# A change to a kernel

A Trainium2 kernel in raw Bass. Each change is traced through the code before it is run; then its result is given, and at the end why.

## The inputs

From the reference program:

~~~python
D_MODEL = 2048
BATCH = 1
SEQ = 256
DEPTH = 2
CHUNK = 64
N_META = 16
N_MIXERS = 2
N_MLA = (DEPTH + N_MIXERS - 1) // N_MIXERS
N_LRU = DEPTH // N_MIXERS
MLA_HEADS = 16
Q_LORA = 512
KV_LORA = 512
QK_NOPE = 128
QK_ROPE = 64
V_HEAD = 128
ROPE_THETA = 10000.0
Q_BLOCK = 128
D_RNN = D_MODEL
RNN_BLOCKS = 16
RNN_BW = D_RNN // RNN_BLOCKS
CONV_W = 4
LRU_C = 8.0
D_FF = -(-8 * D_MODEL // (3 * 256)) * 256
RMS_EPS = 1e-6
NEG_BIG = -1e30
HEAD_DIM = 128
N_HEADS = D_MODEL // HEAD_DIM
MIX_WIDTH = N_HEADS * HEAD_DIM
A_HEADS = N_HEADS // 2
A_KV_HEADS = max(1, A_HEADS // 4)
A_GROUP = A_HEADS // A_KV_HEADS
A_Q = A_HEADS * HEAD_DIM
A_KV = A_KV_HEADS * HEAD_DIM
B_HEADS = N_HEADS - A_HEADS
B_QK_DIM = HEAD_DIM // 2
B_V_DIM = HEAD_DIM
B_QK2 = B_HEADS * 2 * B_QK_DIM
B_V = B_HEADS * B_V_DIM
GATE_EVEN = A_Q + B_V
IN_EVEN = A_Q + 2 * A_KV + 2 * B_QK2 + B_V + GATE_EVEN
C_HEADS = N_HEADS
C_WIDTH = C_HEADS * HEAD_DIM
C_PATTERNS = ((128, 1), (512, 4), (2048, 16))
def setup_inputs(seed=0):
    out = dict(first_inputs(seed))
    for name, value in second_inputs(seed + 1).items():
        if name != "x":
            out[name + "_2"] = value
    return out
def setup_inputs(seed=0):
    import zlib
    import numpy as np
    out = dict(_drawn_inputs(seed))
    spreads = {}
    factors = {'norm_mix': 3.775,
     'mla_q_norm': 8.0,
     'mla_kv_norm': 7.499,
     'lru_b_gate_a': 8.0,
     'lru_b_gate_x': 8.0,
     'ln_even_g_2': 4.332,
     'a_q_norm_g_2': 8.0,
     'a_k_norm_g_2': 8.0,
     'b_lambda_q1_2': 8.0,
     'b_lambda_k1_2': 8.0,
     'b_lambda_q2_2': 145.048,
     'b_lambda_k2_2': 81.912,
     'b_subln_g_2': 8.0,
     'ln_odd_g_2': 8.0,
     'final_norm_g_2': 22.292}
    for name, (base, spread) in spreads.items():
        noise = np.random.default_rng([zlib.crc32(name.encode()), seed]).standard_normal(out[name].shape)
        drawn = base * np.exp(spread * noise) if base else spread * noise
        out[name] = __import__('jax').numpy.asarray(drawn.astype(out[name].dtype))
    for name, factor in factors.items():
        out[name] = (out[name] * factor).astype(out[name].dtype)
    return out
~~~

## The kernel

This version passes the check below. Parts that the changes do not touch are left out, as marked.

~~~python
import math
from contextlib import ExitStack
import numpy as np
import concourse.bass as bass
from concourse import mybir
T = 272
M0 = 16
NT = 256
KD = 16
FT = 44
PARTS = [(0, 16), (16, 16), (32, 12)]
NRAW, NW, U = 3, 3, 2048
# ... lines 13 to 66 left out
class Plan:
# ... lines 68 to 93 left out
    def step(self, *s):
        self.steps.append(s)
    def after(self, k, fn):
        self.later.setdefault(self.unit + k, []).append(fn)
    def inside(self, k, block, fn):
        self.within.setdefault(self.unit + k, []).append((block, fn))
# ... lines 100 to 138 left out
        before = self.open.get(which)
# ... lines 140 to 147 left out
def make_plan():
# ... lines 149 to 227 left out
    p.inside(0, 10, lambda: rows_of("mix0", None, 0, 2048.0))
# ... lines 229 to 275 left out
    for q in range(8):
# ... lines 277 to 307 left out
        else:
# ... lines 309 to 311 left out
            p.inside(3, 2, lambda b=b: pv(b))
# ... lines 313 to 362 left out
    def ffn(l, t0, stage, finish, R):
        done = None
        turn = 0
        last = {}
        for pi, (f0, nf) in enumerate(PARTS):
            for j in range(f0 // 2, (f0 + nf) // 2):
# ... lines 369 to 371 left out
                if t0:
                    buffers = (2 * (turn % 2), 2 * (turn % 2) + 1)
                    halves(g, (0, 1, 2, 3), buffers, [last[turn % 2]] if turn > 1 else [])
# ... lines 375 to 378 left out
                p.step("gu_out", l, j, g, 2 * j - f0, turn % 2, last.get(turn % 2), done, t0, R)
                last[turn % 2] = ("hl", l, j)
                turn += 1
# ... lines 382 to 516 left out
    def rope2(name, buf, ready):
        p.mark("turned", "turned", name)
        p.step("rope2", name, buf, ready)
    def head_in(name, buf, g, gain, free):
        for i in range(2):
            p.mark("sqh", "sqh", name, i)
            p.step("head_in", name, buf, i, g, gain, now["tA"], free)
# ... lines 524 to 549 left out
    def t_step(hd, buf="TT2"):
# ... lines 551 to 553 left out
        if hd[1] < 8:
            p.mark("trh", "trh", hd)
            p.step("turn_split", hd, now[buf])
        else:
            p.step("turn", hd, buf, now[buf])
        now["E1"] = ("tr", hd)
    def even_planes(hd):
        p.mark("even planes", "even planes", hd)
        p.step("even_planes", hd)
        now["E1"] = ("even planes", hd)
    def even_weave(hd):
        p.mark("even woven", "even woven", hd)
        p.mark("trh", "trh", hd)
        p.mark("trl", "trl", hd)
        p.step("even_weave", hd, now["TT2"])
    def weave(hd):
        p.mark("woven", "woven", hd, 1)
        p.mark("woven low", "woven", hd, 0)
        p.mark("trh", "trh", hd)
        p.mark("trl", "trl", hd)
        p.step("weave", hd, now["TT2"])
    def v_step(hd, vj, gate, key, silu, vready):
# ... lines 576 to 578 left out
        now["TT2"] = now["v_done"] = ("pv", hd)
        p.step("weigh_split", hd, vj, ("trl", hd), vready)
        p.step("gated", hd, gate, silu, now["OT"])
        now[key] = ("out", "pv", hd)
        emit_o(hd, ("out", "pv", hd))
    def emit_o(hd, ready):
        p.mark("oh", "oh", hd)
        p.mark("ol", "ol", hd)
        p.at["y" + stage_[0], hd[1]] = p.at["ol", hd]
        p.step("emit", hd, ready, now["h_free"])
        now["OT"] = ("ol", hd)
    stage_ = ["e"]
    g = p.group(4, REGM[:2] + VT, "X", 0, "ln_even")
    p.close()
    head_in("kA", "kA", g, "ak", [ffn1])
    for i in range(2):
        p.mark("vh", "vh", g, i)
    p.step("vv_split", g, 2, [ffn1], ("RT", "even"))
    p.give("g", g, 2)
    p.give("g", g, 3)
    v_now = ("out", "g", g, 3)
    ka_in = ("out", "g", g, 1)
    def kA_1():
        roots("kA", ("sqh", "kA", 1), 1e-6, True, None)
        diagonals("kA")
        rope2("kA", "kA", ka_in)
    def kA_2():
        p.take("hsp", "kA")
        p.mark("hsp", "hsp", "kA")
        p.give("hsp", "kA")
        p.step("kA_scale")
        now["tA"] = ("hsp", "kA")
    p.after(0, kA_1)
    p.after(1, kA_2)
    kA_ready = ("out", "hsp", "kA")
    for q in range(4):
        g = p.group(4, REGM[0:2] + WIDE[2:4], "X")
        p.close()
        gb, key = ("gp", "Vp")[q % 2], "gA%d" % (q % 2)
        head_in(("qA", q), "q", g, "aq", done("q_done"))
        halves(g, (2, 3), (gb,), done(key))
        p.step("gate_out", gb, g)
        p.give("g", g, 2)
        p.give("g", g, 3)
        p.mark("silu", "silu", "A", q)
        p.step("gate_silu", gb, ("A", q), ("wide", g, 3))
        q_in = ("out", "g", g, 1)
        def q_step(q=q, q_in=q_in):
            roots(("qA", q), ("sqh", ("qA", q), 1), 1e-6, True, SCALE_A)
            p.mark("rt", "rows", q)
# ... lines 629 to 634 stand in the diff
            v_step(("e", 2 * q + j), q // 2, (gb, j), key, ("silu", "A", q), v_now)
        p.after(0, q_step)
        a, b = ("e", 2 * q), ("e", 2 * q + 1)
        if q == 0:
            p.inside(2, 1, lambda s=s: s(0))
# ... lines 640 to 649 stand in the diff
            hd = ("e", 8 + 2 * q + j)
            p.mark("bb", "bb", hd)
            p.step("bias", hd, 2.0 ** -(2 * q + j + 1), False, now["BB"])
            for m in range(2):
                E = ("E1", "E2")[m]
                soft((hd, m), E, "diff", (j, m), m, None, {"qk": [cur["q"]], "bb": ("bb", hd), "E": now[E],
                                                         "nm": now["nm%d" % m]})
                if m == 0:
                    p.step("normed", hd, (hd, 0), "E1", False, 0)
            p.mark("pp", "pp", hd)
            p.step("differ", hd)
            now["BB"] = now["E2"] = ("pp", hd)
        bufs = ("TT2", "TT3")
        def t_(j):
            t_step(("e", 8 + 2 * q + j), bufs[j])
        def v_(j):
            hd = ("e", 8 + 2 * q + j)
            p.take("pv", hd)
            p.mark("pv", "pv", hd)
            p.give("pv", hd)
            now[bufs[j]] = now["v_done"] = ("pv", hd)
            p.step("weigh_rows", hd, "Vp", j, bufs[j], cur["v"])
            p.step("o_raw", hd, j, now["OT"])
        def q_():
            p.mark("sqh", "sqh", ("o", q))
            p.step("o_square", q, now["tA"])
        def n1_():
            p.mark("ms", "ms", ("o", q))
            p.mark("root", "root", ("o", q))
            p.mark("rt", "rt", ("o", q))
            p.mark("on", "on", q)
            p.step("o_root", q)
        def n2_():
            p.take("ot", q)
            p.mark("ot", "ot", q)
            p.give("ot", q)
            now["tA"] = ("ot", q)
            p.step("o_norm", q, cur["silu"])
            now["g_done"] = ("out", "ot", q)
            for j in range(2):
                emit_o(("e", 8 + 2 * q + j), ("out", "ot", q))
        if q < 3:
            return {0: lambda: s_(0), 2: lambda: (t_(0), s_(1)), 4: lambda: (t_(1), v_(0)),
                    5: lambda: (v_(1), q_(), n1_()), 6: n2_}
        p.mid = lambda: (v_(1), q_())
        return {0: lambda: s_(0), 2: lambda: (t_(0), s_(1)), 4: lambda: (t_(1), v_(0)), 5: n1_, 6: n2_}
    def pair_products(name, sides, fresh=None):
        odd = name[0] == "C"
        g = p.group(4, WIDE, "X", 0, fresh)
        p.close()
        halves(g, (0, 1, 2, 3), ("q", "k"), done("q_done"))
# ... lines 701 to 729 left out
    p.inside(1, 1, p.mid)
# ... lines 731 to 738 left out
        def s(j, q=q, slopes=slopes):
            s_step(("o", 2 * q + j), j, "k", j, "bias", slopes[j], [cur["q"]])
        def v(j, q=q):
            v_step(("o", 2 * q + j), j, ("gp", j), "g_done", cur["silu"], cur["v"])
# ... lines 743 to 748 left out
    p.after(3, lambda: p.step("last_gain", ("planes", ("o", 15)), ("woven", ("o", 15), 1), ("woven", ("o", 15), 0)))
# ... lines 750 to 770 left out
def build_program(nc, A, out):
# ... lines 772 to 776 left out
    add, mult, sub, amax = ALU.add, ALU.mult, ALU.subtract, ALU.max
    plan = make_plan()
    with ExitStack() as ctx:
# ... lines 780 to 792 left out
        sqt = sb("sqt", 2 * T)
        acct = sb("acct", 2 * T)
        sml = sb("sml", 224)
        S = sb("S", 6144)
        P = sb("P", 2048, f32r)
# ... lines 798 to 806 left out
        XH, XL, HH, HL = X2[:, :, 0, :], X2[:, :, 1, :], H2[:, :, 0, :], H2[:, :, 1, :]
        XM = xm[:, :].rearrange("p (k n) -> p k n", n=48)
        ident, ones = cst[:, 0:128], cst[:, 128:256]
        R, RKV, RF, DG = (Rt[:, i * T:(i + 1) * T] for i in range(4))
        rows_out = {"R": R, "RKV": RKV, "RF": RF}
        sq = [sqt[:, 0:T], sqt[:, T:2 * T]]
        acc = [acct[:, 0:T], acct[:, T:2 * T]]
        def square_at(what, which, slot):
            if slot is None:
                return acc[which]
            return (sq + [RF])[what[1] % 4 - 1] if what[0] == "c" else sq[slot]
        RT, RTQ, RTK, RTF, RTH, RTX = (sml[:, 192 + 4 * i:196 + 4 * i] for i in range(6))
        root = {"RT": RT, "RTQ": RTQ, "RTK": RTK, "RTF": RTF}
        RTQA = sml[:, 216:220]
        ssq = sml[:, 220:224]
        eps6 = sml[:, 21:22]
        spc = sml[:, 3:19]
        spn = sml[:, 168:184]
        nlam = sml[:, 19:20]
        subg = sml[:, 20:21]
        nm = [sml[:, 24 + 4 * i:28 + 4 * i] for i in range(2)]
        den = [sml[:, 32 + 4 * i:36 + 4 * i] for i in range(2)]
        tmp16 = [sml[:, 48 + 16 * i:64 + 16 * i] for i in range(6)]
        gfe = sml[:, 152:168]
        lm = sml[0:64, :]
        cosM, sinM, mask = tab[:, 0:272], tab[:, 272:544], tab[:, 544:960]
        cosA, sinA, D, LC = tab[:, 0:256], tab[:, 256:512], tab[:, 512:1024], tab[:, 1024:1536]
        def pcol(name, i=0):
            return par[:, PCOL[name] + i:PCOL[name] + i + 1]
        def gain_of(g):
            return gfe[:, g[1]:g[1] + 1] if g[0] == "gfe" else pcol(*g)
        c_ = [S[:, i * T:(i + 1) * T] for i in range(8)]
        hsq = [S[:, 4 * T * q:4 * T * (q + 1)] for q in (2, 3, 4, 0)]
        qb = [[S[:, (3 * s + i) * T:(3 * s + i + 1) * T] for i in range(3)] for s in range(2)]
        o_k = 6 * T
        kb = [[S[:, o_k + (2 * s + i) * T:o_k + (2 * s + i + 1) * T] for i in range(2)] for s in range(2)]
        o_v = 10 * T
        vb = [[S[:, o_v + (3 * s + i) * 256:o_v + (3 * s + i + 1) * 256] for i in range(3)] for s in range(2)]
        o_r = o_v + 6 * 256
        kr = S[:, o_r:o_r + T]
        o_s = o_r + T
        Sm_ = [S[:, o_s:o_s + 432], S[:, o_s + 432:o_s + 864]]
        TT = S[:, o_s + 864:o_s + 864 + 656]
        gbuf = [S[:, i * 2 * T:(i + 1) * 2 * T] for i in range(4)]
        xbp = two(S[:, 0:552])
        xc, rr, ii, uu, aa = (two(S[:, 552 + 2 * T * i:552 + 2 * T * (i + 1)]) for i in range(5))
        yg = two(S[:, 3272:3784])
        hs = two(S[:, 3784:4328])
        gw = [S[:, 4328:4840], S[:, 4840:5352]]
        buf = {n: S[:, 512 * i:512 * (i + 1)] for i, n in enumerate(
# ... lines 857 to 863 stand in the diff
        def crossed_plane(hd, a):
            x = CROSSED[hd[1] % 2].bitcast(u16)[:, 512 * a:512 * a + 512]
            return x.rearrange("p (q k n) -> p k q n", q=2, k=2)
        def woven(a):
            return WOVEN.bitcast(u16).rearrange("p (k q n a) -> p a k q n", k=2, q=2, a=2)[:, a]
        TTH, TTL, VH, VL = (P[:, 512 * i:512 * (i + 1)] for i in range(4))
        tA, OT, BB, E1, E2 = buf["tA"], buf["OT"], buf["BB"], buf["E1"], buf["E2"]
        RO = R[:, M0:T]
        def wide_pairs(dst):
            return [yg] if dst == "yg" else [two(buf[x] if x in buf else gbuf[x][:, 0:2 * NT]) for x in dst]
        last_gain = [buf[x] for x in ("Vp", "kA", "vA", "E2")]
        last_h = [[ht[:, 4 * T * m + 512 * j:4 * T * m + 512 * j + 512] for m in range(4)] for j in range(2)]
        last_sq = [sqt[:, 0:512], acct[:, 0:512]]
        last_ss = [sml[:, 48 + 4 * j:52 + 4 * j] for j in range(2)]
        last_part, last_rt = ([sml[:, c + j:c + j + 1] for j in range(2)] for c in (56, 58))
        names = sorted(set(plan.value) | {f"bank{b}" for b in range(8)} | {"hi", "lo", "vec"})
        sems = {n: ctx.enter_context(nc.semaphore(f"s_{n}")) for n in names}
        s_raw = [ctx.enter_context(nc.semaphore(f"s_raw{i}")) for i in range(NRAW)]
        s_first = {(n, j): ctx.enter_context(nc.semaphore(f"s_first{n}_{j}")) for n in range(3) for j in range(pieces(n) - 1)}
        s_h = [ctx.enter_context(nc.semaphore(f"s_h{i}")) for i in range(len(H_PARTS))]
        s_gw = [ctx.enter_context(nc.semaphore(f"s_gw{i}")) for i in range(2)]
        s_par, s_cst, s_lam, s_tabA, s_tabB, s_gain, s_out = (
            ctx.enter_context(nc.semaphore(f"s_{n}")) for n in ("par", "cst", "lams", "tabA", "tabB", "last_gain", "out"))
        s_even_crossed = ctx.enter_context(nc.semaphore("s_even_crossed"))
        s_crossed = ctx.enter_context(nc.semaphore("s_crossed"))
        s_hi, s_lo, s_vec, s_unit, s_tile = (sems[n] for n in ("hi", "lo", "vec", "unit", "tile"))
        s_bank = [sems[f"bank{b}"] for b in range(8)]
        def when(*name):
            sem, value = plan.at[name]
            return sems[sem], value
        def arrived(n, j):
            if j < pieces(n) - 1:
                return s_first[n, j], 16
            return s_raw[n % NRAW], 16 * (n // NRAW + 1)
        def piece(n, j):
            size = SEQ[n][2] * SEQ[n][3] // pieces(n)
            at_raw, at_w = (n % NRAW) * U + j * size, (n % NW) * U + j * size
            return raw[:, at_raw:at_raw + size], WHt[:, at_w:at_w + size], WLt[:, at_w:at_w + size]
        def source(n, j=0):
            name, i, nk, nc_ = SEQ[n]
            size = nk * nc_ // pieces(n)
            return A[name][i][:, j * size:(j + 1) * size]
        block = ctx.enter_context(nc.Block())
        @block.sync
        def _(s):
            def load(n, j=0):
                s.dma_start(piece(n, j)[0], source(n, j)).then_inc(arrived(n, j)[0], 16)
            def load_h(i):
                k0, k1 = H_PARTS[i]
                s.dma_start(hx[:, KD + k0 * T:KD + k1 * T], A["h0"][:, KD + k0 * T:KD + k1 * T]).then_inc(s_h[i], 16)
# ... lines 914 to 965 left out
        def _(t):
            def own(*name):
                b, turn = plan.bank[name]
                if turn > 1:
                    t.wait_ge(s_bank[b], turn - 1)
# ... lines 971 to 1127 left out
            def soft(name, E, mode, arg, slot, rows, need):
                r0, r1 = 0, 128
                if mode == "diff":
                    j, m = arg
                    r0, r1 = 64 * m, 64 * m + 64
                    q, k = two(buf["q"])[r0:r1, j, :], two(buf["k"])[r0:r1, j, :]
                else:
                    j, b, kj = arg
                    q, k = two(buf["q"])[:, j, :], two(buf[b])[:, kj, :]
                bank = own("sc", name)
                for ready in need["qk"]:
                    t.wait_ge(*when(*ready))
                t.matmul(bank[:, 0:256], q[:, 0:128], k, start=True, stop=True)
                t.matmul(bank[:, 256:512], q[:, 128:256], k, start=True, stop=True).then_inc(sems["sc"], 1)
            def weigh_split(hd, vj, turned, vready):
                bank = own("pv", hd)
                t.wait_ge(*when(*turned))
                t.wait_ge(*when(*vready))
                o, at = bank[:, 0:256], slice(128 * vj, 128 * vj + 128)
                for i in range(2):
                    keys = slice(256 * i, 256 * i + 256)
                    vh, vl = two(VH)[:, i, at], two(VL)[:, i, at]
                    t.matmul(o, vh, TTH[:, keys], start=i == 0, stop=False)
                    t.matmul(o, vh, TTL[:, keys], start=False, stop=False)
                    m = t.matmul(o, vl, TTH[:, keys], start=False, stop=i == 1)
                m.then_inc(sems["pv"], 1)
            def turn(hd):
                bank = own("tr", hd)
                t.wait_ge(*when("pp", hd))
                for kt in range(2):
                    for qt in range(2):
                        m = t.transpose(bank[:, 256 * kt + 128 * qt:256 * kt + 128 * qt + 128],
                                        E1[:, 256 * qt + 128 * kt:256 * qt + 128 * kt + 128], ident)
                m.then_inc(sems["tr"], 1)
            def weigh_rows(hd, V, vj, b, vready):
                bank = own("pv", hd)
                t.wait_ge(*when("out", "tr", hd))
                t.wait_ge(*when(*vready))
                Vt = two(buf[V])
                for qt in range(2):
                    o = bank[:, 128 * qt:128 * qt + 128]
                    for kt in range(2):
                        m = t.matmul(o, buf[b][:, 256 * kt + 128 * qt:256 * kt + 128 * qt + 128],
                                     Vt[:, kt, 128 * vj:128 * vj + 128], start=kt == 0, stop=kt == 1)
                m.then_inc(sems["pv"], 1)
            def turn_out(q):
                bank = own("ot", q)
                t.wait_ge(*when("on", q))
                for i in range(4):
                    m = t.transpose(bank[:, 128 * i:128 * i + 128], tA[:, 128 * i:128 * i + 128], ident)
                m.then_inc(sems["ot"], 1)
            t.wait_ge(*when("warm"))
            for _ in range(3):
                t.matmul(PB[7][:, 0:512], sqt[:, 0:128], sqt[:, 0:512], start=True, stop=True)
            def attention(what, *a):
                if what == "row_stat":
                    row_stat(*a)
                elif what == "mla_pv":
# ... lines 1186 to 1193 stand in the diff
                if at in plan.moved:
                    continue
                if what == "unit":
                    unit(*a)
                elif what == "stat":
                    stat(*a)
                elif what == "under":
                    under()
                elif what == "row_stat":
                    row_stat(*a)
                elif what == "spread_end":
                    spread_end(*a)
                elif what == "mla_scores":
                    mla_scores(*a)
                elif what == "mla_transposes":
                    mla_transposes(*a)
                elif what == "mla_pv":
                    mla_pv(*a)
                elif what == "lam":
                    lam()
                elif what == "gates":
                    gates(*a)
                elif what == "roots":
                    roots(*a)
                elif what == "kA_scale":
                    head_spread()
                elif what == "o_norm":
                    turn_out(a[0])
                elif what == "weigh_rows":
                    weigh_rows(*a)
                elif what == "soft":
                    soft(*a)
                elif what in ("turn", "turn_split"):
                    turn(a[0])
                elif what == "weigh_split":
                    weigh_split(*a)
        @block.scalar
        def _(a):
            def split_high(n, j=0):
                if n < NU:
                    r, hi, _ = piece(n, j)
                    a.wait_ge(*arrived(n, j))
                    if n >= NW:
                        a.wait_ge(*when("unit", n - NW))
                    a.activation(hi, r, ACT.Copy).then_inc(s_hi, 1)
            def prologue():
                a.dma_start(hx[:, 0:KD + T], A["h0"][:, 0:KD + T]).then_inc(s_h[0], 16)
                a.wait_ge(*when("den"))
                a.activation(sml[:, 20:21], sml[:, 32:33], ACT.Identity)
                for i, (k0, k1) in enumerate(H_PARTS):
# ... lines 1244 to 1285 left out
            def meta_rows():
                a.wait_ge(*when("xh", "c", 7))
                a.activation(XM[:, :, 0:32], XH[:, 4:8, 0:32], ACT.Copy).then_inc(sems["xm"], 1)
# ... lines 1289 to 1295 left out
            def halves(g, tiles, dst, free):
                for k in free:
                    a.wait_ge(*when(*k))
                for at, i in enumerate(tiles):
                    b = plan.bank["g", g, i][0]
                    a.wait_ge(*when("tile", g, i))
                    a.activation(wide_pairs(dst)[at // 2][:, at % 2, :], PB[b][:, NT:2 * NT], ACT.Copy).then_inc(sems["half"], 1)
            def uq_out(q, g):
# ... lines 1304 to 1307 left out
                for i in range(2):
                    b = plan.bank["g", g, i][0]
                    a.wait_ge(*when("tile", g, i))
                    a.activation(qb[q % 2][i], PB[b][:, 0:T], ACT.Copy).then_inc(s_bank[b], 1)
            def v_out(q, g):
# ... lines 1313 to 1317 left out
                for i, (c0, n) in enumerate(KV_COLS):
                    b = plan.bank["g", g, 2 + i][0]
                    a.wait_ge(*when("tile", g, 2 + i))
                    if n == 16:
                        a.activation(vb[q % 2][i][0:16, :], PB[b][32:48, 0:256], ACT.Copy).then_inc(sems["vm"], 1)
                        continue
                    a.activation(vb[q % 2][i][0:n, :], PB[b][0:n, 0:256], ACT.Copy,
# ... lines 1325 to 1331 left out
            def mla_transposes(hd):
# ... lines 1333 to 1336 left out
                a.activation(TT[:, 0:384], PB[b][:, 0:384], ACT.Copy).then_inc(s_bank[b], 1)
            def mla_pv(hd):
                b = plan.bank["pv", hd][0]
                a.wait_ge(*when("pv", hd))
                a.activation(HH[:, hd, :], PB[b][:, 0:T], ACT.Copy).then_inc(sems["oh"], 1)
# ... lines 1342 to 1348 left out
            def gu_out(l, j, g, k, turn, before, down, t0, r):
                n = T - t0
                gg, u = two(gbuf[2 * turn][:, 0:2 * n]), two(gbuf[2 * turn + 1][:, 0:2 * n])
# ... lines 1352 to 1356 left out
                a.activation(HH[:, k:k + 2, t0:T], u, ACT.Copy).then_inc(sems["hh"], 1)
# ... lines 1358 to 1378 left out
                a.wait_ge(*when("uu", q))
                a.activation(uu, uu, ACT.Sqrt).then_inc(sems["su"], 1)
            def product(q, free):
                a.wait_ge(*when("yg", q))
                a.activation(yg, yg, ACT.Gelu_apprx_tanh).then_inc(sems["gelu"], 1)
                a.wait_ge(*when("gy", q))
                if q == 0:
                    a.wait_ge(*when(*free))
                a.activation(HH[:, 2 * q:2 * q + 2, M0:T], hs[:, :, M0:T], ACT.Copy).then_inc(sems["yh"], 1)
            def head_in(name, b, i, g, gain, tfree, free):
                bk = plan.bank["g", g, i][0]
                a.wait_ge(*when("tile", g, i))
                a.wait_ge(*when(*tfree))
                a.activation(tA[:, 256 * i:256 * i + 256], PB[bk][:, 0:NT], ACT.Square).then_inc(sems["sqh"], 1)
            def vv_out(V, g, at, free, ready):
                a.wait_ge(*when(*ready))
                for k in free:
                    a.wait_ge(*when(*k))
                for j in range(2):
                    b = plan.bank["g", g, at + j][0]
                    a.wait_ge(*when("tile", g, at + j))
                    a.activation(two(buf[V])[:, j, :], PB[b][:, 0:256], ACT.Copy, scale=RT[:, j:j + 1]).then_inc(s_bank[b], 1)
            def vv_split(g, at, free, ready):
                a.wait_ge(*when(*ready))
                for k in free:
                    a.wait_ge(*when(*k))
                for j in range(2):
                    b = plan.bank["g", g, at + j][0]
                    a.wait_ge(*when("tile", g, at + j))
                    a.activation(two(VH)[:, j, :], PB[b][:, 0:256], ACT.Copy, scale=RT[:, j:j + 1]).then_inc(sems["vh"], 1)
            def turn_split(hd, before):
                bk = plan.bank["tr", hd][0]
                a.wait_ge(*when("tr", hd))
                a.wait_ge(*when(*before))
                a.activation(TTH, PB[bk][:, :], ACT.Copy).then_inc(sems["trh"], 1)
            def even_planes(hd):
                a.wait_ge(*when("pp", hd))
                if hd[1]:
                    a.wait_ge(s_even_crossed, 16 * hd[1])
                a.activation(EVEN_PLANES.bitcast(u16).rearrange("p (a n) -> p a n", a=2), halfwords(E1),
                             ACT.Copy).then_inc(sems["even planes"], 1)
            def even_cross(hd):
                a.wait_ge(*when("even planes", hd))
                if hd[1]:
                    a.wait_ge(*when("even woven", ("e", hd[1] - 1)))
                x = EVEN_CROSSED.bitcast(u16).rearrange("p (g n) -> p g n", n=128)
                a.dma_start(x, EVEN_PLANES.bitcast(u16), transpose=True).then_inc(s_even_crossed, 16)
            def even_weave(hd, free):
                a.wait_ge(s_even_crossed, 16 * (hd[1] + 1))
                if hd[1]:
# ... lines 1429 to 1439 stand in the diff
                    a.wait_ge(*when("pv", ("e", 15)))
                if hd[1] >= 2:
                    for i in range(2):
                        a.wait_ge(*when("woven", ("o", hd[1] - 2), i))
                x = CROSSED[hd[1] % 2].bitcast(u16).rearrange("p (g n) -> p g n", n=128)
                a.dma_start(x, PLANES.bitcast(u16), transpose=True).then_inc(s_crossed, 16)
            def weave(hd, free):
                a.wait_ge(s_crossed, 16 * (hd[1] + 1))
                if hd[1]:
                    a.wait_ge(*when("trl", ("o", hd[1] - 1)))
                a.activation(woven(1), crossed_plane(hd, 1), ACT.Copy).then_inc(sems["woven"], 1)
                a.wait_ge(*when(*free))
                a.wait_ge(*when("woven", hd, 1))
                a.wait_ge(*when("woven", hd, 0))
                a.activation(TTH, WOVEN, ACT.Copy).then_inc(sems["trh"], 1)
            def gate_silu(b, name, ready):
                a.wait_ge(*when(*ready))
                a.activation(buf[b], buf[b], ACT.Silu).then_inc(sems["silu"], 1)
            def soft(name, E, mode, arg, slot, rows, need):
                x = buf[E]
                a.wait_ge(*when("mx", name))
                for i in range(2):
                    m = a.activation(x[:, 256 * i:256 * i + 256], x[:, 256 * i:256 * i + 256], ACT.Exp,
                                     bias=nm[slot][:, i:i + 1], accum_out=den[slot][:, i:i + 1])
                m.then_inc(sems["ex"], 1)
            def turn(hd, b, before):
                bk = plan.bank["tr", hd][0]
                a.wait_ge(*when("tr", hd))
                if before:
                    a.wait_ge(*when(*before))
                a.activation(buf[b], PB[bk][:, :], ACT.Copy).then_inc(s_bank[bk], 1)
            def o_raw(hd, j, free):
                b = plan.bank["pv", hd][0]
                a.wait_ge(*when("pv", hd))
                a.wait_ge(*when(*free))
                a.activation(OT[:, 256 * j:256 * j + 256], PB[b][:, 0:256], ACT.Copy).then_inc(s_bank[b], 1)
            def o_square(q, tfree):
                for j in range(2):
                    a.wait_ge(*when("out", "pv", ("e", 8 + 2 * q + j)))
                a.wait_ge(*when(*tfree))
                for i in range(4):
                    c = slice(128 * i, 128 * i + 128)
                    m = a.activation(tA[:, c], OT[:, c], ACT.Square, accum_out=ssq[:, i:i + 1])
                m.then_inc(sems["sqh"], 1)
            def emit(hd, ready, hfree):
                o = OT[:, 256 * (hd[1] % 2):256 * (hd[1] % 2) + 256]
                a.wait_ge(*when(*ready))
                a.wait_ge(*when(*hfree))
                a.activation(HH[:, hd[1], M0:T], o, ACT.Copy).then_inc(sems["oh"], 1)
            def last_square(g, m, j):
# ... lines 1490 to 1500 left out
            def finish(g):
                for j in range(2):
# ... lines 1503 to 1508 left out
                    for i in range(2):
                        x = last_h[j][i]
                        a.activation(x, x, ACT.Copy, scale=last_rt[j]).then_inc(sems["adone"], 1)
            for what, *x in plan.steps:
# ... lines 1513 to 1543 left out
                elif what == "even_planes":
                    even_planes(*x)
                elif what == "even_cross":
                    even_cross(*x)
                elif what == "even_weave":
                    even_weave(*x)
# ... lines 1550 to 1579 left out
                elif what == "turn":
                    turn(*x)
                elif what == "turn_split":
                    turn_split(*x)
# ... lines 1584 to 1598 left out
        def _(v):
# ... lines 1600 to 1603 left out
            def split_low(n, j=0):
                if n < NU:
                    r, hi, lo = piece(n, j)
                    v.wait_ge(s_hi, piece_no(n, j))
                    v.tensor_tensor(lo, r, hi.bitcast(f32), sub).then_inc(s_lo, 1)
            def low_rows(k, gain, t0):
                v.scalar_tensor_tensor(XL[:, k, t0:T], h[:, k, t0:T], gain, XH[:, k, t0:T].bitcast(f32),
                                       mult, sub).then_inc(sems["xl"], 1)
            def prologue():
# ... lines 1613 to 1615 left out
                v.memset(sqt[:, 0:512], 1.0).then_inc(sems["set"], 1)
# ... lines 1617 to 1710 left out
            def c_split(half, free):
                for i in range(4 * half, 4 * half + 4):
                    gain = pcol("q_norm", i) if i < 4 else pcol("kv_norm", i - 4)
                    v.wait_ge(*when("xh", "c", i))
                    v.scalar_tensor_tensor(XL[:, i, :], c_[i], gain, XH[:, i, :].bitcast(f32), mult, sub).then_inc(sems["xl"], 1)
# ... lines 1716 to 1769 left out
            def mla_pv(hd):
                b = plan.bank["pv", hd][0]
                v.wait_ge(*when("oh", hd))
                v.tensor_tensor(HL[:, hd, :], PB[b][:, 0:T], HH[:, hd, :].bitcast(f32), sub).then_inc(s_bank[b], 1)
# ... lines 1774 to 1819 left out
            def lam():
                v.wait_ge(*when("out", "lam"))
                then(v.tensor_tensor(nlam, sml[:, 151:152], sml[:, 150:151], sub))
                v.wait_ge(s_vec, vec[0])
                v.tensor_scalar(nlam, nlam, LAMBDA_INIT, None, sub).then_inc(sems["const"], 1)
            def gu_out(l, j, g, k, turn, before, down, t0, r):
                n = T - t0
                gg, u = two(gbuf[2 * turn][:, 0:2 * n]), two(gbuf[2 * turn + 1][:, 0:2 * n])
# ... lines 1828 to 1831 left out
                if t0:
                    wide_out(g, (0, 1, 2, 3), (2 * turn, 2 * turn + 1))
# ... lines 1834 to 1840 left out
                v.tensor_tensor(HL[:, k:k + 2, t0:T], u, HH[:, k:k + 2, t0:T].bitcast(f32), sub).then_inc(sems["hl"], 1)
# ... lines 1842 to 1891 left out
            def product(q, free):
# ... lines 1893 to 1896 left out
                v.tensor_tensor(HL[:, 2 * q:2 * q + 2, M0:T], hs[:, :, M0:T], HH[:, 2 * q:2 * q + 2, M0:T].bitcast(f32),
                                sub).then_inc(sems["yl"], 1)
# ... lines 1899 to 1911 left out
            def head_in(name, b, i, g, gain, tfree, free):
# ... lines 1913 to 1919 left out
                v.scalar_tensor_tensor(two(buf[b])[:, i, :], PB[bk][:, 0:NT], pcol(gain), RO, mult, mult).then_inc(s_bank[bk], 1)
# ... lines 1921 to 1946 left out
            def rope2(name, b, ready):
# ... lines 1948 to 1951 left out
                turn_rows(two(buf[b]), cos, sin, two(BB), 64)
            def kA_scale():
                b = plan.bank["hsp", "kA"][0]
                v.wait_ge(*when("hsp", "kA"))
                v.wait_ge(*when("turned", "kA"))
                v.tensor_tensor(buf["kA"], buf["kA"], PB[b][:, :], mult).then_inc(s_bank[b], 1)
            def gate_out(b, g):
                wide_out(g, (2, 3), (b,))
            def qk_out(g, r):
                wide_out(g, (0, 1, 2, 3), ("q", "k"), r)
            def vv_split(g, at, free, ready):
                for j in range(2):
                    b = plan.bank["g", g, at + j][0]
                    v.wait_ge(*when("vh", g, j))
                    v.scalar_tensor_tensor(two(VL)[:, j, :], PB[b][:, 0:256], RT[:, j:j + 1], two(VH)[:, j, :].bitcast(f32),
                                           mult, sub).then_inc(s_bank[b], 1)
            def turn_split(hd, before):
                bk = plan.bank["tr", hd][0]
                v.wait_ge(*when("trh", hd))
                v.tensor_tensor(TTL, PB[bk][:, :], TTH.bitcast(f32), sub).then_inc(s_bank[bk], 1)
            def rows(q, before):
                v.wait_ge(*when("rt", ("qA", q)))
                if before:
                    v.wait_ge(*when(*before))
                v.tensor_copy(RTQA, RTH).then_inc(sems["rt"], 1)
            def bias(hd, slope, lc, before):
                v.wait_ge(*when(*before))
                if lc:
                    m = v.scalar_tensor_tensor(BB, D, -slope, LC, mult, add)
                else:
                    m = v.tensor_scalar(BB, D, -slope, None, mult)
                m.then_inc(sems["bb"], 1)
            def soft(name, E, mode, arg, slot, rws, need):
                b = plan.bank["sc", name][0]
                x = buf[E]
                v.wait_ge(*when("sc", name))
                v.wait_ge(*when(*need["E"]))
                if mode == "rows":
                    j = arg[0]
                    v.wait_ge(*when(*rws))
                    for i in range(2):
                        m = v.tensor_scalar(x[:, 256 * i:256 * i + 256], PB[b][:, 256 * i:256 * i + 256],
                                            RTQA[:, 2 * j + i:2 * j + i + 1], None, mult)
                else:
                    v.wait_ge(*when(*need["bb"]))
                    m = v.scalar_tensor_tensor(x, PB[b][:, :], SCALE_B if mode == "diff" else SCALE_A, BB, mult, add)
                m.then_inc(s_bank[b], 1)
                v.wait_ge(*when("out", "sc", name))
                v.wait_ge(*when(*need["nm"]))
                v.tensor_reduce(nm[slot][:, 0:2], two(x), AX, amax, negate=True).then_inc(sems["mx"], 1)
                v.wait_ge(*when("ex", name))
# ... lines 2003 to 2009 stand in the diff
                    v.wait_ge(*when("trh", ("o", hd[1] - 1)))
                else:
                    v.wait_ge(*when("pv", ("e", 15)))
                v.tensor_copy(woven(0), crossed_plane(hd, 0)).then_inc(sems["woven low"], 1)
                v.wait_ge(*when("trh", hd))
                v.tensor_tensor(TTL, WOVEN, TTH.bitcast(f32), sub).then_inc(sems["trl"], 1)
            def normed(hd, name, E, final, slot):
                x = buf[E]
                v.wait_ge(*when("rc", name))
                for i in range(2):
                    m = v.tensor_scalar(x[:, 256 * i:256 * i + 256], x[:, 256 * i:256 * i + 256], den[slot][:, i:i + 1], None, mult)
                if final:
                    m.then_inc(sems["pp"], 1)
                else:
                    then(m)
            def differ(hd):
                if hd == ("e", 8):
                    v.wait_ge(*when("nlam"))
                v.wait_ge(*when("rc", (hd, 1)))
                then(v.tensor_scalar(den[1][:, 0:2], den[1][:, 0:2], nlam, None, mult))
                v.wait_ge(s_vec, vec[0])
                for i in range(2):
                    c = slice(256 * i, 256 * i + 256)
                    m = v.scalar_tensor_tensor(E1[:, c], E2[:, c], den[1][:, i:i + 1], E1[:, c], mult, add)
                m.then_inc(sems["pp"], 1)
            def gated(hd, gate, silu, free):
                b = plan.bank["pv", hd][0]
                o = OT[:, 256 * (hd[1] % 2):256 * (hd[1] % 2) + 256]
                v.wait_ge(*when("pv", hd))
                v.wait_ge(*when(*silu))
                v.wait_ge(*when(*free))
                v.tensor_tensor(o, PB[b][:, 0:256], two(buf[gate[0]])[:, gate[1], :], mult).then_inc(s_bank[b], 1)
            def o_root(q):
                v.wait_ge(*when("sqh", ("o", q)))
                v.tensor_scalar(ssq, ssq, 1.0 / 128, 1e-5, mult, add).then_inc(sems["ms"], 1)
                v.wait_ge(*when("root", ("o", q)))
                v.reciprocal(ssq, ssq).then_inc(sems["rt"], 1)
                v.wait_ge(*when("rt", ("o", q)))
                for j in range(2):
                    v.wait_ge(*when("out", "pv", ("e", 8 + 2 * q + j)))
                for i in range(4):
                    c = slice(128 * i, 128 * i + 128)
                    m = v.tensor_scalar(tA[:, c], OT[:, c], ssq[:, i:i + 1], None, mult)
                m.then_inc(sems["on"], 1)
            def o_norm(q, silu):
                b = plan.bank["ot", q][0]
                v.wait_ge(*when("ot", q))
                if q == 0:
                    v.wait_ge(*when("subg"))
                v.wait_ge(*when(*silu))
                v.scalar_tensor_tensor(OT, PB[b][:, :], subg, buf["gp"], mult, mult).then_inc(s_bank[b], 1)
            def emit(hd, ready, hfree):
                o = OT[:, 256 * (hd[1] % 2):256 * (hd[1] % 2) + 256]
                v.wait_ge(*when("oh", hd))
                v.tensor_tensor(HL[:, hd[1], M0:T], o, HH[:, hd[1], M0:T].bitcast(f32), sub).then_inc(sems["ol"], 1)
# ... lines 2065 to 2088 left out
            for what, *x in plan.steps:
# ... lines 2090 to 2195 left out
                elif what == "turn_split":
                    turn_split(*x)
# ... lines 2198 to 2205 left out
                elif what == "even_weave":
                    even_weave(*x)
# ... lines 2208 to 2224 left out
        def _(g):
            for what, *x in plan.steps:
# ... lines 2227 to 2234 left out
                elif what == "planes":
# ... lines 2236 to 2241 left out
                    g.tensor_copy(PLANES.bitcast(u16).rearrange("p (a n) -> p a n", a=2), halfwords(buf[E])).then_inc(sems["planes"], 1)
# ... lines 2243 to 2359 left out
~~~

## The check

Each version is built for the chip and then run in the instruction-level simulator with its race detector on. The run must end, and the outputs must be finite and agree with the reference within bounds. A version can fail by a data race, a semaphore race, a deadlock, NaN or inf, wrong values, a read of memory that it has not written, or a refusal by the build. The simulator fills memory that was never written with NaN and refuses most reads of bytes that still belong to an earlier tile. The race detector takes semaphore waits and drains, with what follows from them, as order. Queue order serves between TensorE's matmuls and transposes, except in the row-tile case below; on another engine it does not order a compute instruction's write after an earlier compute instruction's read, whatever the distance. It also counts as data races, when nothing orders them, two engines on one PSUM bank and 32-partition quadrant, reads included; two matmuls from different row tiles of one tiling mode into one bank and quadrant; and two Pool instructions in which different Q7 cores both read or both write the same 16 partitions, the cores being counted from each operand's start partition. A wait on an engine's compute instruction covers its earlier compute instructions. Most reads of SBUF or PSUM bytes last written under another tensor's name are refused, padding included.

## Change 1, to the kernel above

~~~diff
--- before.py
+++ after.py
@@ -629,6 +629,8 @@
             p.step("rows", q, now["RTQA"])
             now["RTH"] = ("rows", q)
             rope2(("qA", q), "q", q_in)
+            if q:
+                even_planes(("e", 2 * q - 1))
         def s(j, q=q):
             s_step(("e", 2 * q + j), j, "kA", q // 2, "rows", None, [("turned", ("qA", q)), kA_ready], ("rows", q))
         def v(j, q=q, gb=gb, key=key):
@@ -640,10 +642,13 @@
         else:
             p.after(1, lambda s=s: s(0))
         p.after(2, lambda a=a: even_planes(a))
-        p.inside(3, 1, lambda s=s, a=a: (p.step("even_cross", a), even_weave(a), s(1)))
-        p.after(4, lambda v=v, b=b: (v(0), even_planes(b)))
-        p.after(5, lambda b=b: (p.step("even_cross", b), even_weave(b)))
-        p.after(6, lambda v=v: v(1))
+        p.inside(3, 2, lambda s=s, a=a: (p.step("even_cross", a), s(1)))
+        p.after(4, lambda a=a: even_weave(a))
+        if q == 3:
+            p.after(4, lambda b=b: even_planes(b))
+        p.after(5, lambda v=v, b=b: (p.step("even_cross", b), v(0)))
+        p.after(6, lambda b=b: even_weave(b))
+        p.inside(7, 1, lambda v=v: v(1))
     cur = {}
     def diff_pair(q):
         def s_(j):
@@ -857,7 +862,7 @@
             ("q", "k", "Vp", "gp", "kA", "vA", "E1", "E2", "BB", "TT2", "OT", "tA"))}
         buf["TT3"] = buf["kA"]
         u16 = mybir.dt.uint16
-        EVEN_PLANES, EVEN_CROSSED = sqt[:, 0:512], acct[:, 0:512]
+        EVEN_PLANES, EVEN_CROSSED, EVEN_WOVEN = sqt[:, 0:512], acct[:, 0:512], buf["vA"]
         PLANES, CROSSED, WOVEN = buf["kA"], (buf["vA"], buf["Vp"]), buf["TT2"]
         def halfwords(x):
             return x.bitcast(u16).rearrange("p (n a) -> p a n", a=2)
@@ -1186,8 +1191,8 @@
                     mla_pv(*a)
                 elif what == "weigh_rows":
                     weigh_rows(*a)
-                elif what == "turn_split":
-                    turn(a[0])
+                elif what == "weigh_split":
+                    weigh_split(*a)
                 elif what == "soft":
                     soft(*a)
             for at, (what, *a) in enumerate(plan.steps):
@@ -1429,11 +1434,12 @@
                     a.wait_ge(*when("trl", ("e", hd[1] - 1)))
                 for i in range(2):
                     x = EVEN_CROSSED.bitcast(u16)[:, 512 * i:512 * i + 512].rearrange("p (q k n) -> p k q n", q=2, k=2)
-                    m = a.activation(woven(i), x, ACT.Copy)
+                    w = EVEN_WOVEN.bitcast(u16).rearrange("p (k q n a) -> p a k q n", k=2, q=2, a=2)[:, i]
+                    m = a.activation(w, x, ACT.Copy)
                 m.then_inc(sems["even woven"], 1)
                 a.wait_ge(*when(*free))
                 a.wait_ge(*when("even woven", hd))
-                a.activation(TTH, WOVEN, ACT.Copy).then_inc(sems["trh"], 1)
+                a.activation(TTH, EVEN_WOVEN, ACT.Copy).then_inc(sems["trh"], 1)
             def crossed(hd):
                 a.wait_ge(*when("planes", hd))
                 if hd[1] == 0:
@@ -2003,7 +2009,7 @@
                 v.reciprocal(den[slot][:, 0:2], den[slot][:, 0:2]).then_inc(sems["rc"], 1)
             def even_weave(hd, free):
                 v.wait_ge(*when("trh", hd))
-                v.tensor_tensor(TTL, WOVEN, TTH.bitcast(f32), sub).then_inc(sems["trl"], 1)
+                v.tensor_tensor(TTL, EVEN_WOVEN, TTH.bitcast(f32), sub).then_inc(sems["trl"], 1)
             def weave(hd, free):
                 v.wait_ge(s_crossed, 16 * (hd[1] + 1))
                 if hd[1]:
~~~

### Trace

1. Hunks in the diff's order.
 - 629: `q_step` of pair q ends with `even_planes(("e", 2 * q - 1))` when q > 0. It reads E1, writes EVEN_PLANES (sqt) and raises "even planes".
 - 640: the schedule of `even_cross`, `even_weave`, `v(0)` and `v(1)` moves. `v(1)` goes to `inside(7, 1)`.
 - 857: the new name EVEN_WOVEN is `buf["vA"]`, which is S columns 2560 to 3071.
 - 1186: PE's `attention` gains "weigh_split" and loses "turn_split".
 - 1429: ScalarE weaves into EVEN_WOVEN and copies that to TTH.
 - 2003: VectorE's TTL reads EVEN_WOVEN.

2. Unit arithmetic. A group has 4 tiles of 128 columns over KD = 16. U = 2048 columns hold 4 × 512, which suggests 4 units per group. The body of `group` is left out, but the branch `if q == 3: p.after(4, ...)` agrees. With u as the unit at pair q's registration, `after(4)` of q is `after(0)` of q+1, and `inside(7, 1)` of q lies in the same unit as `inside(3, 2)` of q+1.

3. Order for q = 0, with a = e0 and b = e1.
 - Unit 2: s(0) inside, then planes(e0) after it.
 - Unit 3: cross(e0) and s(1) inside.
 - After 4: weave(e0) is registered first, then `q_step` of q = 1, which ends in planes(2·1−1 = e1).
 - After 5: cross(e1), v(0), then s(0) for e2.
 - After 6: weave(e1), then planes(e2).
 - Inside 7: block 1 is v(1) for e1, block 2 is cross(e2) and s(1) for e3.
 - After 8: weave(e2), then planes(e3).
 The pattern repeats. For q = 3 there is no later `q_step`, so the `if` supplies planes(e7). Each of the eight heads gets exactly one planes, one cross, one weave and one v.

4. Does s(0) of e2 overwrite E1 before planes(e1) has read it? `even_planes` sets `now["E1"] = ("even planes", hd)` at after 4. The soft for e2 is recorded at after 5, and VectorE does `v.wait_ge(*when(*need["E"]))`. The `s_step` that forms `need` is left out for these heads; its diff twin passes `now[E]`. Planes(e1) itself waits for "pp" of e1. For e7 the next E1 writer printed is the diff stage's soft, later in the plan. The E1 reads are ordered.

5. Are sqt and acct still safe? planes(e1) waits `s_even_crossed` ≥ 16·1, so the e0 DMA has read EVEN_PLANES. cross(e1) waits "even planes" e1 and "even woven" e0, which precede it on the ScalarE queue at after 4. weave(e1) waits 16·2 = 32. A middle trip: planes(e4) waits 64, cross(e4) waits "even woven" e3, weave(e4) waits 80. Last: planes(e7) waits 112 and weave(e7) 128. Only one DMA is ever in flight, because each planes waits for the former DMA's full count; a full multiple of 16 is what the Trainium skill's DMA page requires. No count is ambiguous.

6. TTH and TTL reuse. weave(e2) is recorded at after 8, when `now["TT2"]` is ("pv", e1), set by v(1) in unit 7. weave(e1) at after 6 sees ("pv", e0) from after 5. ScalarE waits on it with `a.wait_ge(*when(*free))` before writing TTH, and VectorE's TTL write follows "trh". Had v(1) been recorded after weave(e2), the wait would name the wrong head; it is not.

7. EVEN_WOVEN bytes. Could another live value be in vA? In the printed even stage V of heads e0 to e7 goes to VH and VL in P, and the other buffers in use are q, k, Vp, gp, kA, E1, E2, BB, TT2, OT and tA. The LRU's slices and hsq overlap 2560 to 3071, but those belong to earlier stages; ScalarE has passed the `RT` and `ffn1` waits in `vv_split`. How the omitted lines use vA is not visible. The tensor name stays S.

8. EVEN_WOVEN hazards. Both activations write it; the wait on "even woven" covers both before `a.activation(TTH, EVEN_WOVEN, ...)`. VectorE reads after "trh". The next weave waits ("trl", hd−1), and that VectorE instruction followed "trh", so both readers are done. The two halfword planes fill all 1024 u16 slots, so nothing unwritten is read.

9. Later users of vA. CROSSED[0] is vA in the odd stage; its first DMA waits ("pv", ("e", 15)). PE ran weigh_split(e7), which waited "trl" e7, well before that. This closes.

10. PE dispatch. The steps inside units now include weigh_split, so `attention` must know it, and the hunk adds it. Is a turn_split still inside a unit? The printed inside blocks hold, among others, row_stat, weigh_rows and o_square (`p.mid`), pv, cross and soft; none is turn_split, and `t_` in the diff pairs has heads ≥ 8, giving "turn" at top level. The odd heads' lines 743 to 748 are left out.

11. Deadlock in unit 7: PE block 1 waits "trl" e1. That comes from weave(e1) at after 6, earlier in the ScalarE and VectorE lists, depending on cross(e1) and ("pv", e0), also earlier. Then `gated` waits "pv", `emit` waits "out"; block 2's soft follows. ScalarE's cross(e2) needs only planes(e2) and woven(e1). No cycle appears in these lines.

12. Gate buffers. Pair q's gate is rewritten in `halves` of q+2, called after units u+4 to u+7 are emitted, so v(1) inside u+7 has already set `now[key] = ("out", "pv", e(2q+1))`. For q = 3 the gate is Vp; the diff stage's V write comes from left-out lines, but ScalarE's `emit` of e7 waits "out" of pv, and with two four-unit groups v(1) still comes first.

13. The "q" buffer and RTQA: s(1) in block 2 of unit u+3 still precedes `head_in` of q+1 and `rows(q+1)` at after 4. Moving from block 1 to block 2 changes no dependency. PSUM banks for pv keep their turn order in the plan.

14. Weighing: no fault was met. The riskiest new access is the EVEN_WOVEN write into vA, closed by the "trl" wait and by the ("pv", e15) wait before CROSSED. What remains is the unseen lines of `group`, `s_step` and the diff stage. The forecast is that the version passes.

Verdict before the run: it passes the check (chance of passing: 84 in 100).

### Result

The version passed the check. It also gave the right result on a Trainium2 chip.

## Why change 1 passed

A near version deadlocked:

~~~text
DeadlockException: Deadlock detected!
simulate(): machine quiescent with 41 timeline(s) still parked — deadlock:
  core 0 I-17996: parked on SemWait { wait: SyncWait { sync_type: semaphore, id: 105, ant_name: Some("s_bank2"), wait_mode: sem_ge_imm, wait_value: Some(70), wait_reg: None }, receive_overhead_ns: 29 }
  core 0 I-18014
~~~

From that version to this one:

~~~diff
--- before.py
+++ after.py
@@ -1192,6 +1192,6 @@
                 elif what == "weigh_rows":
                     weigh_rows(*a)
-                elif what == "turn_split":
-                    turn(a[0])
+                elif what == "weigh_split":
+                    weigh_split(*a)
                 elif what == "soft":
                     soft(*a)
~~~

The easiest break was on TensorE. `p.inside(7, 1, lambda v=v: v(1))` now places an odd even-stage head's `weigh_split` inside a unit. The main loop skips moved steps (`if at in plan.moved: continue`). Steps inside a unit go through `attention`, an if/elif chain with no `else`, so an unlisted step is dropped silently. `elif what == "weigh_split": weigh_split(*a)` keeps it. The lines that fill `plan.moved` are left out.

The near version differs only there: it lists `turn_split` and not `weigh_split`. The products for e1, e3, e5 and e7 would then not be issued, while ScalarE and VectorE still run their parts of those heads. `gated` waits on `when("pv", hd)`, whose count falls short, so it does not release the bank with `then_inc(s_bank[b], 1)`. A wait on `s_bank2` ≥ 70 that is never met fits this: likely `own`'s `t.wait_ge(s_bank[b], turn - 1)`, or an "out" wait on that bank. The message names neither the engine nor the line. The rule comes from the code: every increment that the plan counts and that a wait relies on must have an instruction that makes it.

The woven bytes in `vA` are held by the "trl" waits and, before the odd stage, by `a.wait_ge(*when("pv", ("e", 15)))`.

The trace in hindsight. The forecast was right. Step 10 decided it: it asked whether `attention` knew every step now placed inside units, and found the branch added. Steps 3, 5 and 6 recount correctly: one planes, cross, weave and v for each of e0 to e7, and waits of 64 and 80 for e4, 112 and 128 for e7.



Step 2's four units per group, step 4's `need`, step 7's use of vA in omitted lines, step 10's "at top level" for `turn`, and step 12's order for q = 3 rested on left-out lines or a guess. The pass shows that none of them led to a failure in this run. The chip run gave the right result as well.

To carry over. When a schedule change moves a step that has TensorE work inside a unit, check that the dispatcher which runs such steps lists that step's name. A chain without an `else` drops that work silently, and waits on its planned increments then hang.
